# A change to a kernel

A Trainium2 kernel in raw Bass for eight cores. Each change is traced through the code before it is run; then its result is given, and at the end why.

## The inputs

From the reference program:

~~~python
D_MODEL = 1024
BATCH = 8
SEQ = 2048
DEPTH = 4
N_META = 16
EXPAND = 2
D_INNER = EXPAND * D_MODEL
POOL_WINDOWS = (2, 4, 8, 16)
N_POOL_GROUPS = len(POOL_WINDOWS)
POOL_GROUP = D_INNER // N_POOL_GROUPS
GLA_HEADS = 4
GLA_DK_TOTAL = D_INNER // 2
GLA_DK = GLA_DK_TOTAL // GLA_HEADS
GLA_DV = D_INNER // GLA_HEADS
GATE_RANK = 16
GATE_TAU = 16.0
CHUNK = 64
EPS = 1e-6
N_POOL_LAYERS = (DEPTH + 1) // 2
N_GLA_LAYERS = DEPTH // 2
GLA_IN = 2 * GLA_DK_TOTAL + 2 * D_INNER + GATE_RANK
kernel_name = "hybrid_pool_gla_meta_trunk"
def setup_inputs(seed: int = 0) -> dict:
    key = jax.random.key(seed)
    ks = jax.random.split(key, 16)
    f32 = jnp.float32
    nrm = lambda k, shape, s: jax.random.normal(k, shape, f32) * s
    return {
        "x": nrm(ks[0], (BATCH, SEQ, D_MODEL), 1.0),
        "meta": nrm(ks[1], (N_META, D_MODEL), 1.0),
        "final_norm": 1.0 + nrm(ks[2], (D_MODEL,), 0.02),
        "pool_norm": 1.0 + nrm(ks[3], (N_POOL_LAYERS, D_MODEL), 0.02),
        "pool_w_in": nrm(ks[4], (N_POOL_LAYERS, D_MODEL, 2 * D_INNER), D_MODEL ** -0.5),
        "pool_w_grp": nrm(ks[5], (N_POOL_LAYERS, N_POOL_GROUPS, POOL_GROUP, POOL_GROUP), POOL_GROUP ** -0.5),
        "pool_scale": 1.0 + nrm(ks[6], (N_POOL_LAYERS, D_INNER), 0.02),
        "pool_w_out": nrm(ks[7], (N_POOL_LAYERS, D_INNER, D_MODEL), D_INNER ** -0.5),
        "gla_norm": 1.0 + nrm(ks[8], (N_GLA_LAYERS, D_MODEL), 0.02),
        "gla_w_in": nrm(ks[9], (N_GLA_LAYERS, D_MODEL, GLA_IN), D_MODEL ** -0.5),
        "gla_w_gate2": nrm(ks[10], (N_GLA_LAYERS, GATE_RANK, GLA_DK_TOTAL), GATE_RANK ** -0.5),
        "gla_b_gate": nrm(ks[11], (N_GLA_LAYERS, GLA_DK_TOTAL), 0.1),
        "gla_head_norm": 1.0 + nrm(ks[12], (N_GLA_LAYERS, D_INNER), 0.02),
        "gla_w_out": nrm(ks[13], (N_GLA_LAYERS, D_INNER, D_MODEL), D_INNER ** -0.5),
    }
~~~

## The kernel

This version passes the check below. Parts that the changes do not touch are left out, as marked.

~~~python
from contextlib import ExitStack
import heapq
import numpy as np
import concourse.bass as bass
import concourse.mybir as mybir
from concourse.bass_utils import run_bass_kernel_spmd
F32 = mybir.dt.float32
BF16 = mybir.dt.bfloat16
AF = mybir.ActivationFunctionType
ALU = mybir.AluOpType
D = 1024
SEQ = 2048
NMETA = 16
L = SEQ + NMETA
NT = 17
DI = 2048
WINS = (2, 4, 8, 16)
EPS = 1e-6
ENGS = ("pe", "act", "dve", "pool", "sp")
class Buf:
    __slots__ = ("name", "lw", "rd", "psum", "lo", "hi", "phase", "over")
    def __init__(self, name, psum=False, lo=None, hi=None, phase=None):
        self.name = name
        self.lw = None
        self.rd = []
        self.psum = psum
        self.lo, self.hi, self.phase = lo, hi, phase
        self.over = []
class Op:
    __slots__ = ("i", "eng", "fn", "deps", "dur", "tail", "sem", "bytes", "idx", "semval", "done", "prio", "users", "nd", "vc", "start", "lat", "port", "boost", "rl")
class Prog:
    SEM = 120.0
    PE_SLACK = 200.0
    DMA_NS_PER_BYTE = 1.0 / 300.0
    DMA_FIX = 2200.0
    def __init__(self):
        self.ops = []
        self.dsems = {}
        self.boost = 0.0
        self.slack = 0.0
    def _touch(self, op, reads, writes):
        deps = {}
        def need(o, raw):
            if o is None or o is op:
                return
            deps[o.i] = deps.get(o.i, False) or raw
# ... lines 47 to 70 left out
    def _new(self, eng, fn, reads, writes, dur, tail):
        op = Op()
        op.i = len(self.ops)
        op.eng, op.fn, op.dur, op.tail = eng, fn, dur, tail
        op.sem, op.bytes, op.lat, op.port, op.boost = None, 0, 0.0, False, self.boost
        op.prio = (op.i, op.i)
        self.ops.append(op)
        self._touch(op, reads, writes)
        return op
    def op(self, eng, fn, reads, writes, dur, tail=150.0, port=False):
        o = self._new(eng, fn, reads, writes, dur, tail)
        o.port = port
        return o
    def dma(self, queue, sem, fn, reads, writes, nbytes, turn=False):
        op = self._new(queue, fn, reads, writes, 1230.0 if turn else 570.0 if queue == "pool" else 60.0, 0.0)
        op.lat = op.rl = -1300.0 if turn else 0.0
        op.sem, op.bytes = sem, 1.6 * nbytes if turn else nbytes
        if turn:
            op.lat += self.slack
        self.dsems.setdefault(sem, 0)
        return op
# ... lines 92 to 106 left out
        def release(o):
            t = 0.0
            for d in o.deps:
                do = ops[d]
                lat = self.SEM + (self.PE_SLACK if o.eng == "pe" else 0.0)
                if do.eng == o.eng and do.sem is None:
                    lat = 0.0
                t = max(t, do.done + lat)
            heapq.heappush(future[o.eng], (t, o.prio, o.i))
# ... lines 116 to 235 left out
    def emit(self, nc, E):
        esem = {e: E(nc.semaphore("s_" + e)) for e in ENGS}
        dsem = {s: E(nc.semaphore("d_" + s)) for s in self.dsems}
        block = E(nc.Block())
        def replay(e, h):
            for waits, o in self.q[e]:
                for k, v in waits.items():
                    h.wait_ge(esem[k] if k in esem else dsem[k], v)
                ins = o.fn(h)
                if ins is None:
                    continue
                if o.sem is not None:
                    ins.then_inc(dsem[o.sem], 16)
                else:
                    ins.then_inc(esem[e], 1)
        @block.tensor
        def _(h):
            replay("pe", h)
        @block.scalar
        def _(h):
            replay("act", h)
        @block.vector
        def _(h):
            replay("dve", h)
        @block.gpsimd
        def _(h):
            replay("pool", h)
        @block.sync
        def _(h):
            replay("sp", h)
def host_consts():
    c = np.zeros((128, 384), np.float32)
    c[:, 320:336] = np.tile(np.concatenate([np.triu(np.ones((16, 16), np.float32)), np.zeros((16, 16), np.float32)]), (4, 1))
    c[:, 0:128] = np.triu(np.ones((128, 128), np.float32))
    c[:, 128:256] = np.eye(128, dtype=np.float32)
    inv = np.ones((4, 16), np.float32)
    for g, w in enumerate(WINS):
        for t in range(16):
            inv[g, t] = float(w) / min(t + 1, w)
    c[:, 256:320] = inv.reshape(1, 64)
    return c
BLOCKS = [([0, 1], 0, 144)] + [([2 * k, 2 * k + 1], 144 + 256 * (k - 1), 256) for k in range(1, 8)] + [([16], 1936, 128)]
NB = len(BLOCKS)
BOOST = 8000.0
PEN = (1, 2, 3)
SLACK = 2000.0
GROUPS = (1, 3, 2, 0)
LAG = {2: 2, 4: 2, 8: 4, 16: 4}
def tile_col0(i):
    return 0 if i == 0 else NMETA + (i - 1) * 128
def free_n(ap):
    n = 1
    for s in ap.shape[1:]:
        n *= s
    return n
def build(n_layers=4):
    nc = bass.Bass("TRN2", target_bir_lowering=False, dynamic_dma_scratch_size=4096)
    dt = lambda name, shape: nc.dram_tensor(name, shape, F32, kind="ExternalInput").ap()
    x = dt("x", [128, 8 * L])
    gainT = dt("gainT", [128, 40])
    gainR = dt("gainR", [5, 1024])
    wpack = dt("wpack", [16, 128, 16384])
    vecp = dt("vecp", [128, 80])
    wglrp = dt("wglrp", [2, 128, 8 * 32])
    wg2p = dt("wg2p", [2, 128, 1024])
    cst = dt("cst", [128, 384])
    out = nc.dram_tensor("out", [128, 8 * SEQ], F32, kind="ExternalOutput").ap()
    P = Prog()
    es = ExitStack()
    E = es.enter_context
    sb = lambda name, shape, dtype: E(nc.sbuf_tensor(name, shape, dtype))
    hS = sb("h", [128, 8 * L], F32)
    h0 = hS[:, 0:8 * BLOCKS[0][2]].rearrange("p (k n) -> p k n", k=8)
    hT = [None] + [hS[:, 8 * c0:8 * (c0 + n)].rearrange("p (k n) -> p k n", n=D) for _, c0, n in BLOCKS[1:]]
    hnT = sb("hnT", [128, 8, L], BF16)
    Wt = [[sb("W%d%d" % (s, p), [128, 4096], BF16) for p in range(4)] for s in range(2)]
    tri = sb("tri", [128, 128], BF16)
    seg = sb("seg", [128, 512], BF16)
    kem = sb("kem", [128, 2, 4, 32], BF16)
    mtri = sb("mtri", [128, 16], BF16)
    ones = sb("ones", [128, 128], BF16)
    invw = sb("invw", [128, 48], F32)
    vec = sb("vec", [128, 80], F32)
    nbias = sb("nbias", [128, 16], F32)
    gT = sb("gT", [128, 40], F32)
    epsc = sb("epsc", [128, 1], F32)
    nst = sb("nst", [128, 2], F32)
    Wglr = sb("Wglr", [128, 8, 32], BF16)
    wg2 = sb("wg2", [128, 512], BF16)
    glrT = sb("glrT", [128, L], BF16)
    gB = sb("gB", [128, D], F32)
    PS = [E(nc.psum_tensor("ps%d" % i, [128, 512], F32)) for i in range(8)]
    bank = [Buf("bank%d" % i, psum=True) for i in range(8)]
    hb = [[Buf("h%d%d" % (i, k)) for k in range(max(1, BLOCKS[i][2] // 128))] for i in range(NB)]
    hnTb = [Buf("hnT%d" % i) for i in range(NT)]
    Wb = [[[Buf("W%d%d%d" % (s, p, q)) for q in range(4)] for p in range(4)] for s in range(2)]
    b_vec, b_gT = Buf("vec"), Buf("gT")
    b_glrT = [Buf("glrT%d" % i) for i in range(NB)]
    b_wglr, b_wg2 = Buf("wglr"), [Buf("wg2a"), Buf("wg2b")]
    b_gB, b_nst = Buf("gB"), [Buf("nst0"), Buf("nst1")]
    plan = [
        ("Eq", 0, F32, [128, 2, 256]), ("Ek", 2048, F32, [128, 2, 256]),
        ("qe0", 4096, BF16, [128, 2, 256]), ("qe1", 5120, BF16, [128, 2, 256]),
        ("ke0", 6144, BF16, [128, 2, 256]), ("ke1", 7168, BF16, [128, 2, 256]),
        ("kd0", 8192, BF16, [128, 2, 2, 128]), ("kd1", 9216, BF16, [128, 2, 2, 128]),
        ("vb0", 10240, BF16, [128, 512]), ("vb1", 11264, BF16, [128, 512]), ("vb2", 12288, BF16, [128, 512]),
        ("el0", 13312, F32, [128, 2, 2]), ("el1", 13344, F32, [128, 2, 2]),
        ("el2", 13376, F32, [128, 2, 2]), ("el3", 13408, F32, [128, 2, 2]),
        ("U0", 13440, F32, [128, 4, 272]), ("S0", 13440, F32, [128, 512]), ("S1", 15488, F32, [128, 512]),
        ("SB", 17792, F32, [128, 4, 272]), ("la", 17792, F32, [128, 2, 256]), ("Sb00", 19840, BF16, [128, 512]), ("Sb01", 20864, BF16, [128, 512]),
        ("sg0", 22144, F32, [128, 2, 256]), ("gs0", 22144, F32, [128, 2, 256]),
        ("sg1", 24192, F32, [128, 2, 256]), ("gs1", 24192, F32, [128, 2, 256]),
        ("Y0", 26240, BF16, [128, 4, 256]), ("sz0", 26240, BF16, [128, 4, 256]),
        ("Y1", 28288, BF16, [128, 4, 256]), ("sz1", 28288, BF16, [128, 4, 256]),
        ("Y2", 30336, BF16, [128, 4, 256]), ("sz2", 30336, BF16, [128, 4, 256]),
        ("U1", 32384, F32, [128, 4, 272]), ("onesf", 0, F32, [128, 128]), ("grow", 512, F32, [128, 1024]), ("idn", 4608, BF16, [128, 128]), ("hn2", 5120, BF16, [128, 1024]), ("hn3", 7168, BF16, [128, 1024]), ("yt", 32384, F32, [128, 4, 256]),
        ("UX0", 0, F32, [128, 1104]), ("UX1", 4416, F32, [128, 1104]), ("SA", 36736, F32, [128, 4, 272]), ("o2", 36736, BF16, [128, 4, 128]), ("o2s", 37760, F32, [128, 2, 128]),
        ("rs", 38784, F32, [128, 144]), ("os", 39360, BF16, [128, 144]), ("am0", 39808, BF16, [128, 256]),
        ("am1", 40320, BF16, [128, 256]),
        ("gs2", 32384, F32, [128, 2, 256]), ("gs3", 34432, F32, [128, 2, 256]),
        ("sq0", 36736, BF16, [128, 512]), ("y0", 37760, BF16, [128, 512]), ("y1", 38784, BF16, [128, 512]),
        ("st0", 40832, F32, [128, 1]), ("st1", 40864, F32, [128, 1]),
        ("yT00", 26240, BF16, [128, 4, 128]), ("yT01", 27264, BF16, [128, 4, 128]), ("yT10", 28288, BF16, [128, 4, 128]),
        ("yT11", 29312, BF16, [128, 4, 128]), ("yT20", 30336, BF16, [128, 4, 128]), ("yT21", 31360, BF16, [128, 4, 128]), ("Sb10", 41664, BF16, [128, 512]), ("Sb11", 42688, BF16, [128, 512]),
        ("hn0", 43712, BF16, [128, 1024]), ("hn1", 45760, BF16, [128, 1024]),
        ("sqA", 43712, F32, [128, 4, 144]), ("sqh", 41088, BF16, [128, 144]), ("sql", 41376, BF16, [128, 144]),
    ]
    ARENA = 47808
    arena = sb("arena", [128, ARENA // 4], F32)
    base = nc.sbuf_base - ARENA
    A, T = {}, {}
    for name, lo, dtype, shape in plan:
        size = (2 if dtype == BF16 else 4) * int(np.prod(shape[1:]))
        T[name] = nc.alloc_sbuf_tensor_at(name, shape, dtype, offset=base + lo)
        b = Buf(name, lo=lo, hi=lo + size)
        for c in A.values():
            if b.lo < c.hi and c.lo < b.hi:
                b.over.append(c)
                c.over.append(b)
        A[name] = b
    yTT = [nc.alloc_sbuf_tensor_at("yTT%d" % i, [128, 2, 4, 128], BF16, offset=base + 26240 + 2048 * i) for i in range(3)]
    def mm(reads, writes, lst, side=1):
        dur = 0.0
        for o_, l_, r_, st, sp_ in lst:
            dur += max(28.0, (free_n(r_) / 2.4 + 2.5) / side)
        def fn(e):
            ins = None
            for o_, l_, r_, st, sp_ in lst:
                ins = e.matmul(o_, lhsT=l_, rhs=r_, start=st, stop=sp_)
            return ins
        P.op("pe", fn, reads, writes, dur, 170.0)
    def act(reads, writes, out_, in_, func, scale=1.0, bias=0.0, psum=False):
        dur = free_n(in_) / 1.2 + (165.0 if psum else 200.0)
        for v in (scale, bias):
            if not isinstance(v, float):
                dur += 93.0
        kw = {}
        if not (isinstance(bias, float) and bias == 0.0):
            kw["bias"] = bias
        return P.op("act", lambda e: e.activation(out=out_, in_=in_, func=func, scale=scale, **kw), reads, writes, dur, 60.0)
    def dve_dur(n):
        return n / 0.96 + 150.0
    def stt(reads, writes, out_, a, s, b, op0, op1):
        P.op("dve", lambda e: e.scalar_tensor_tensor(out=out_, in0=a, scalar=s, in1=b, op0=op0, op1=op1),
             reads, writes, dve_dur(free_n(out_)) + (0.0 if isinstance(s, float) else 55.0), 40.0, not any(b_.psum for b_ in reads))
    def tt(eng, reads, writes, out_, a, b, op):
        n = free_n(out_)
        P.op(eng, lambda e: e.tensor_tensor(out=out_, in0=a, in1=b, op=op), reads, writes,
             dve_dur(n) if eng == "dve" else n * 1.95 + 180.0, 60.0, not any(b_.psum for b_ in reads))
    def copy(eng, reads, writes, out_, a):
        n = free_n(out_)
        P.op(eng, lambda e: e.tensor_copy(out=out_, in_=a), reads, writes,
             dve_dur(n) if eng == "dve" else n * 1.0 + 190.0, 60.0, eng == "pool")
    def dma(queue, sem, out_, in_, reads, writes, nbytes):
        P.dma(queue, sem, lambda q: q.dma_start(out=out_, in_=in_), reads, writes, nbytes)
    b_tri, b_iw, b_seg, b_kem, b_mtri = Buf("tri"), Buf("iw"), Buf("seg"), Buf("kem"), Buf("mtri")
    b_ones, b_eps, b_nb = Buf("ones"), Buf("eps"), Buf("nb")
    P.op("dve", lambda e: e.memset(ones[:], 1.0), [], [b_ones], 100.0)
    P.op("dve", lambda e: e.memset(epsc[:], EPS), [], [b_eps], 100.0)
    P.op("pool", lambda e: e.memset(kem[:], 0.0), [], [b_kem], 300.0)
    P.op("pool", lambda e: e.memset(seg[:], 1.0), [], [b_seg], 600.0)
    P.op("pool", lambda e: e.memset(seg[:, :].rearrange("p (s m) -> p s m", s=4)[:, :, 0:1], 0.0), [], [b_seg], 200.0)
    def warm(k):
        mm([b_ones], [bank[0]], [(PS[0][:, 0:128], ones[:], ones[:], True, True) for _ in range(k)])
    pscale = lambda j, c: vec[:, 16 * j + c:16 * j + c + 1]
    hnorm = lambda j, c: vec[:, 32 + 16 * j + c:32 + 16 * j + c + 1]
    def load_x(bi):
        tiles, c0, n = BLOCKS[bi]
        dma("pool", "x%d" % bi, hS[:, 8 * c0:8 * (c0 + n)], x[:, 8 * c0:8 * (c0 + n)], [], hb[bi], 128 * 8 * n * 4)
    units = [(li, u) for li in range(n_layers) for u in range(4)]
    def wload(ui, p, c0, c1, dst, name, bufs, after=None):
        op = P.dma("pool", name, lambda q: q.dma_start(out=dst, in_=wpack[ui][:, c0:c1]), [], bufs, 128 * (c1 - c0) * 4)
        if after is not None:
            op.deps[after.i] = True
        return op
    wg_at = {}
    pend = []
    def last_pe():
        return next(o for o in reversed(P.ops) if o.eng == "pe")
    def quarter(ui, p, c, q, dq=None):
        s = ui % 2
        d = q if dq is None else dq
        def go():
            wload(ui, p, c, c + 1024, Wt[s][p][:, 1024 * d:1024 * d + 1024], "W%d%d%d" % (s, p, d), [Wb[s][p][d]], last_pe())
        pend.append((ui, go))
    def pump(k):
        for _ in range(min(k, len(pend))):
            pend.pop(0)[1]()
    def load_unit(ui):
# ... lines 445 to 448 left out
        W = Wt[s]
        if li % 2 == 0:
            if ui == 0:
                wg_at[ui] = (Wt[1][2][:, 2048:4096], Wb[1][2][2:4])
                def piece(p, q):
                    wload(ui, p, 4096 * p + 2048 * q, 4096 * p + 2048 * q + 2048, W[p][:, 2048 * q:2048 * q + 2048],
                          "Wi%d%d" % (p, q), Wb[s][p][2 * q:2 * q + 2])
# ... lines 456 to 458 left out
                load_x(1)
                dma("pool", "cst5", T["idn"][:], cst[:, 128:256], [], [A["idn"]], 65536)
                piece(3, 1)
                load_x(2)
# ... lines 463 to 481 left out
    def defer(k, fn):
        later.append([k, fn])
    def slot():
        due = []
        for it in later:
            it[0] -= 1
            if it[0] <= 0:
                due.append(it)
        for it in due:
            later.remove(it)
        for it in due:
            it[1]()
    rot = [0]
    projs = [(0, 1, 2, 3)]
    def proj_bank():
        b = projs[0][rot[0] % len(projs[0])]
        rot[0] += 1
        return b
    orot = [0]
    outs = [(4, 5, 6)]
    def out_bank():
        b = outs[0][orot[0] % len(outs[0])]
        orot[0] += 1
        return b
    statb = [7]
    def fold(ui, part):
        s = ui % 2
        W = Wt[s]
        wg, wgb = wg_at[ui]
        WuT = W[3][:, :].rearrange("p (q fc n) -> p q fc n", q=2, fc=4)
        wgv = wg.rearrange("p (fc n) -> p fc n", fc=4)
        for mt in (2 * part, 2 * part + 1):
            b = proj_bank()
            q = mt // 4
            mm(Wb[s][3][2 * q:2 * q + 2] + wgb, [bank[b]],
               [(PS[b][:, :], WuT[:, q, fc, (mt % 4) * 128:(mt % 4 + 1) * 128], wgv[:, fc, :], fc == 0, fc == 3) for fc in range(4)])
            if ui == 0 and mt % 2:
                copy("dve", [bank[b]], [Wb[s][0][mt // 2]], W[0][:, mt * 512:(mt + 1) * 512], PS[b][:, :])
            else:
                act([bank[b]], [Wb[s][0][mt // 2]], W[0][:, mt * 512:(mt + 1) * 512], PS[b][:, :], AF.Copy, psum=True)
        if ui != 0 and part == 3:
            for q in range(4):
                quarter(ui, 2, 8192 + 1024 * q, q)
    def fold_later(ui):
        if ui < len(units) and units[ui][0] % 2 == 0:
            for part in range(4):
                defer(part + 1, lambda part=part: fold(ui, part))
    def norm1(eng="pool"):
        n = BLOCKS[0][2]
        hts = [hnTb[0], hnTb[1]]
        m = n // 2
        sqA, sqh, sql = T["sqA"], T["sqh"], T["sql"]
        hf = hnT[:, :, 0:n].bitcast(F32).rearrange("p (k a) m -> p k a m", a=2)
        qa = sqA[:, :, :].rearrange("p k (a m) -> p k a m", a=2)
        act(hb[0], [A["sqA"]], sqA[:, :, :], h0[:, 0:4, :], AF.Square)
        act(hb[0], hts, hf, h0[:, 4:8, :].rearrange("p k (a m) -> p k a m", a=2), AF.Square)
        tt(eng, [A["sqA"]] + hts, hts, hf, qa, hf, ALU.add)
        tt(eng, hts, hts, hf[:, 0:2], hf[:, 0:2], hf[:, 2:4], ALU.add)
        tt(eng, hts, hts, hf[:, 0], hf[:, 0], hf[:, 1], ALU.add)
        sh, sl = [t_[:, :].rearrange("p (a m) -> p a m", a=2) for t_ in (sqh, sql)]
        act(hts, [A["sqh"]], sh, hf[:, 0], AF.Copy)
        tt(eng, hts + [A["sqh"]], [A["sql"]], sl, hf[:, 0], sh, ALU.subtract)
    def norm2(nl):
        n = BLOCKS[0][2]
        hts = [hnTb[0], hnTb[1]]
        sqh, sql = T["sqh"], T["sql"]
        sbk = proj_bank() if statb[0] is None else statb[0]
        mm([A["sqh"], A["sql"], b_ones], [bank[sbk]], [(PS[sbk][:, 0:n], ones[:], sqh[:, 0:n], True, False),
                                                       (PS[sbk][:, 0:n], ones[:], sql[:, 0:n], False, True)])
        r = PS[sbk][:, 0:n]
        b_rb = bank[sbk]
        act([b_rb, b_eps], [b_rb], r, r, AF.Ln, scale=1.0 / D, bias=epsc[:, 0:1], psum=True)
        act([b_rb], [b_rb], r, r, AF.Exp, scale=-0.5, psum=True)
        o0 = 0 if nl < 4 else NMETA
        for kc in range(8):
            o_ = hnT[:, kc, 0:n] if nl < 4 else h0[:, kc, o0:n]
            stt(hb[0] + [b_rb, b_gT], hts if nl < 4 else hb[0], o_, h0[:, kc, o0:n], gT[:, nl * 8 + kc:nl * 8 + kc + 1], r[:, o0:n],
                ALU.mult, ALU.mult)
        if nl == 4:
            dma("sp", "out0", out[:, 0:8 * (n - NMETA)].rearrange("p (k n) -> p k n", k=8), h0[:, :, o0:n], hb[0], [], 128 * 8 * (n - NMETA) * 4)
    nrot = [0]
    def norm_t(nl, bi):
        tiles, c0, n = BLOCKS[bi]
        for k, t_ in enumerate(tiles):
            i = nrot[0]
            nrot[0] += 1
            hname = "hn%d" % (i % (4 if nl == 0 else 2))
            hn, b_hn, st, b_st = T[hname], A[hname], nst[:, i % 2:i % 2 + 1], b_nst[i % 2]
            hk, b_hk = hT[bi][:, k, :], hb[bi][k]
            P.op("act", lambda e, hn=hn, hk=hk, st=st: e.activation(out=hn[:, :], in_=hk, func=AF.Square, accum_out=st[:, 0:1]),
                 [b_hk], [b_hn, b_st], 1250.0, 60.0)
            act([b_st, b_eps], [b_st], st[:, 0:1], st[:, 0:1], AF.Ln, scale=1.0 / D, bias=epsc[:, 0:1])
            act([b_st], [b_st], st[:, 0:1], st[:, 0:1], AF.Exp, scale=-0.5)
            if nl == 4:
                stt([b_hk, b_st, b_gB], [b_hk], hk, hk, st[:, 0:1], gB[:, :], ALU.mult, ALU.mult)
                dma("sp", "out%d" % (1 + i % 4), out[:, D * (t_ - 1):D * t_], hk, [b_hk], [], 128 * D * 4)
                continue
            stt([b_hk, b_st, b_gB], [b_hn], hn[:, :], hk, st[:, 0:1], gB[:, :], ALU.mult, ALU.mult)
            c = c0 + 128 * k
            if nl == 0 and bi in PEN:
                for g in range(2):
                    b = out_bank()
                    mm([b_hn, A["idn"]], [bank[b]],
                       [(PS[b][:, 128 * q:128 * q + 128], hn[:, 512 * g + 128 * q:512 * g + 128 * q + 128], T["idn"][:, :], True, True) for q in range(4)])
                    src = PS[b][:, :].rearrange("p (q m) -> p q m", q=4)
                    if g:
                        act([bank[b]], [hnTb[t_]], hnT[:, 4 * g:4 * g + 4, c:c + 128], src, AF.Copy, psum=True)
                    else:
                        copy("dve", [bank[b]], [hnTb[t_]], hnT[:, 4 * g:4 * g + 4, c:c + 128], src)
            else:
                P.slack = SLACK
                P.dma("sp", hname, lambda q, hn=hn, c=c: q.dma_start_transpose(out=hnT[:, :, c:c + 128], in_=hn[:, :]), [b_hn], [hnTb[t_]], 262144, True)
                P.slack = 0.0
    def gain_load(nl):
        dma("sp", "gB", gB[:, :], gainR[nl:nl + 1, :].to_broadcast([128, D]), [], [b_gB], 128 * D * 4)
    def glr_block(bi):
        tiles, c0, n = BLOCKS[bi]
        b = proj_bank() if statb[0] is None else statb[0]
        mm([hnTb[t_] for t_ in tiles] + [b_wglr], [bank[b]],
           [(PS[b][32 * q:32 * q + 32, 0:n], Wglr[:, 2 * q + e_, :], hnT[:, 2 * q + e_, c0:c0 + n], e_ == 0, e_ == 1)
            for e_ in range(2) for q in range(4)], 2)
        act([bank[b]], [b_glrT[bi]], glrT[:, c0:c0 + n], PS[b][:, 0:n], AF.Copy, psum=True)
    def after_block(li, bi):
        nl = li + 1 if li + 1 < n_layers else 4
        gated = nl < n_layers and nl % 2 == 1
        if bi == 0:
            norm1()
            def rest():
                norm2(nl)
                if gated:
                    defer(2, lambda: glr_block(bi))
            defer(3, rest)
        else:
            norm_t(nl, bi)
            if gated:
                defer(4, lambda: glr_block(bi))
    def gla_consts(j):
        dma("pool", "wglr", Wglr[:, :, :], wglrp[j].rearrange("p (kc n) -> p kc n", kc=8), hb[NB - 1], [b_wglr], 128 * 8 * 32 * 4)
        for hd in range(2):
            load_wg2(j, hd)
    def load_wg2(j, hd):
        k = hd % 2
        dma("pool", "wg2%d" % k, wg2[:, k * 256:(k + 1) * 256], wg2p[j][:, hd * 256:(hd + 1) * 256], [b_wglr], [b_wg2[k]], 128 * 1024)
    def resid(Wo, wb, y, yb, lo):
        n = BLOCKS[0][2]
        w = n - lo
        for g in range(4):
            b = out_bank()
            po = PS[b][:, 0:2 * w].rearrange("p (f m) -> p f m", f=2)
            mm(yb + wb, [bank[b]],
               [(po[:, f, :], Wo[:, kc, (2 * g + f) * 128:(2 * g + f + 1) * 128], y(kc), kc == 0, kc == 3)
                for f in range(2) for kc in range(4)])
            hh = h0[:, 2 * g:2 * g + 2, lo:n]
            tt("dve", [bank[b]] + hb[0], hb[0], hh, hh, po, ALU.add)
    def resid_t(bi, Wo, wb, y, yb):
        for k in range(len(BLOCKS[bi][0])):
            for g in range(2):
                b = out_bank()
                mm(yb[k] + wb, [bank[b]], [(PS[b][:, :], y(kc, k), Wo[:, kc, 512 * g:512 * g + 512], kc == 0, kc == 3) for kc in range(4)])
                hh = hT[bi][:, k, 512 * g:512 * g + 512]
                tt("dve", [bank[b], hb[bi][k]], [hb[bi][k]], hh, hh, PS[b][:, :], ALU.add)
    def pool_layer(li, ui0):
        j = li // 2
        projs[0] = (0, 1, 2, 3)
        outs[0] = (4, 5, 6)
        statb[0] = 7
        for gi in range(4):
            ui = ui0 + gi
            u = GROUPS[gi]
            w = WINS[u]
            s = ui % 2
            W = Wt[s]
# ... lines 654 to 656 left out
            def pool_block(bi, gi=gi, ui=ui, s=s, Wo=Wo, w=w, u=u, Wc=Wc, Wz=Wz):
                tiles, c0, n = BLOCKS[bi]
                rd = [hnTb[t_] for t_ in tiles]
                run = w in (8, 16)
                Un = "U%s%d" % ("X" if run else "", (gi * NB + bi) % 2)
# ... lines 662 to 664 left out
                Y = T[Yn]
                seg_of = lambda a, m: a[:, 0:4 * m].rearrange("p (k m) -> p k m", k=4)
                if run:
                    U = seg_of(T[Un][:, 16:], e_)
# ... lines 669 to 671 left out
                def zproj(ks=(0, 1)):
                    for k in ks:
                        b = proj_bank()
                        pz = PS[b][:, 0:2 * n].rearrange("p (f m) -> p f m", f=2)
                        mm(rd + Wb[s][1][2 * k:2 * k + 2], [bank[b]],
                           [(pz[:, f, :], Wz[:, k, kc, f * 128:(f + 1) * 128], hnT[:, kc, c0:c0 + n], kc == 0, kc == 7)
                            for f in range(2) for kc in range(8)])
                        sg = T["sg%d" % k]
# ... lines 680 to 682 left out
                        act([sgb], [sgb], sg[:, :, 0:n], sg[:, :, 0:n], AF.Exp, scale=-1.0)
                        tt("dve", [bank[b], sgb], [A[Yn]], Y[:, 2 * k:2 * k + 2, 0:n], pz, sg[:, :, 0:n], ALU.mult)
                def uproj(ks=(0, 1)):
                    if 0 not in ks:
                        pass
                    elif bi == 0:
                        P.op("pool", lambda e, U=U: e.memset(U[:, :, 0:16], 0.0), [], [A[Un]], 200.0)
                    else:
                        pn = BLOCKS[bi - 1][2]
                        copy("pool", [A[Uo]], [A[Un]], U[:, :, 0:16], Up[:, :, pn:pn + 16])
                    if 0 in ks and run and bi < 2:
                        P.op("pool", lambda e: e.memset(T[Un][:, 0:16], 0.0), [], [A[Un]], 200.0)
                    for k in ks:
                        b = proj_bank()
                        pu = PS[b][:, 0:2 * n].rearrange("p (f m) -> p f m", f=2)
                        mm(rd + Wb[s][0], [bank[b]],
                           [(pu[:, f, :], Wc[:, kc, (2 * k + f) * 128:(2 * k + f + 1) * 128], hnT[:, kc, c0:c0 + n], kc == 0, kc == 7)
                            for f in range(2) for kc in range(8)])
                        for f in range(2):
                            act([bank[b], b_vec], [A[Un]], U[:, 2 * k + f, 16:16 + n], pu[:, f, :], AF.Copy,
                                scale=pscale(j, u * 4 + 2 * k + f), psum=True)
                def chain():
                    def finish():
                        if bi == 0:
                            resid(Wo, Wb[s][2], lambda kc: Y[:, kc, 0:n], [A[Yn]], 0)
                        else:
                            resid_t(bi, Wo, Wb[s][2], lambda kc, k: Y[:, kc, 128 * k:128 * k + 128], [[A[Yn]]] * 2)
                        if gi == 3:
                            after_block(li, bi)
                        if bi == NB - 1:
                            load_unit(ui + 2)
# ... lines 714 to 717 left out
                    if run:
                        fin = "SA" if bi % 2 else "SB"
                        F = seg_of(T[fin][:, :, :].rearrange("p k m -> p (k m)"), e_)
                        P.op("dve", lambda e: e.tensor_tensor_scan(
                            out=T[fin][:, :, :].rearrange("p k m -> p (k m)")[:, 0:4 * e_], data0=T[Un][:, 16:16 + 4 * e_], data1=T[Un][:, 16 - w:16 - w + 4 * e_],
                            initial=0.0, op0=ALU.add, op1=ALU.subtract), [A[Un]], [A[fin]], 4 * e_ * 2 / 0.96 + 154.0, 40.0, True)
                    for dst, src, a, d in steps if not run else []:
                        sn = Un if src == "U" else src
                        tt("pool", [A[sn]], [A[dst]], T[dst][:, :, a:e_], T[sn][:, :, a:e_], T[sn][:, :, a - d:e_ - d], ALU.add)
                        fin = dst
                    if w == 2:
                        fin = "SA" if bi % 2 else "SB"
                        tt("pool", [A[Un]], [A[fin]], T[fin][:, :, 16:e_], U[:, :, 15:e_ - 1], U[:, :, 16:e_], ALU.subtract)
                        if bi == 0:
                            P.op("pool", lambda e, fin=fin: e.memset(T[fin][:, :, 16:17], 0.0), [], [A[fin]], 200.0)
                        F = T[fin]
                        stt([A[fin], A[Yn]], [A[Yn]], Y[:, :, 0:n], F[:, :, 16:e_], 0.5, Y[:, :, 0:n], ALU.mult, ALU.mult)
                        defer(LAG[w], finish)
                        return
                    if not run:
                        F = T[fin]
                    if bi == 0:
                        iw = invw[:, u * 16 - 16:u * 16].unsqueeze(1).to_broadcast([128, 4, 16])
                        tt("dve", [A[fin], b_iw], [A[fin]], F[:, :, 16:32], F[:, :, 16:32], iw, ALU.mult)
                    stt([A[fin], A[Un]], [A[fin]], F[:, :, 16:e_], F[:, :, 16:e_], 1.0 / w, U[:, :, 16:e_], ALU.mult, ALU.subtract)
                    tt("dve", [A[fin], A[Yn]], [A[Yn]], Y[:, :, 0:n], F[:, :, 16:e_], Y[:, :, 0:n], ALU.mult)
                    defer(LAG[w], finish)
                return zproj, uproj, chain
            if li == 0 and gi == 0:
                fold(0, 0)
                fold(0, 1)
                warm(60)
                norm1("dve")
                norm2(0)
                fold(0, 2)
# ... lines 753 to 756 left out
            for bi, (zproj, uproj, chain) in enumerate(parts):
# ... lines 758 to 788 left out
                if gi == 1 and bi == 0 and li + 1 < n_layers:
                    gla_consts((li + 1) // 2)
    kds = [[[Buf("kd%d%d%d" % (p_, dc, i_)) for i_ in range(2)] for dc in range(2)] for p_ in range(2)]
    def gla_layer(li, ui0):
        j = li // 2
        last = li == n_layers - 1
        steps = [(hd, bi) for hd in range(4) for bi in range(NB)]
        NS = len(steps)
# ... lines 797 to 799 left out
        def offs_of(bi):
            tiles, c0, n = BLOCKS[bi]
            return [(t_, tile_col0(t_) - c0, NMETA if t_ == 0 else 128) for t_ in tiles]
        def tok(bi):
            return bi > 0
        def weights(hd):
            s = (ui0 + hd) % 2
            W = Wt[s]
            return s, [W[0][:, 0:2048].rearrange("p (kc n) -> p kc n", kc=8), W[0][:, 2048:4096].rearrange("p (kc n) -> p kc n", kc=8),
                       W[1][:, :].rearrange("p (kc n) -> p kc n", kc=8), W[2][:, :].rearrange("p (kc n) -> p kc n", kc=8),
                       W[3][:, :].rearrange("p (oc n) -> p oc n", oc=4)]
        def gates(k_):
            if k_ >= NS:
                return
            hd, bi = steps[k_]
            tiles, c0, n = BLOCKS[bi]
            el, b_el = T["el%d" % (k_ % 4)], A["el%d" % (k_ % 4)]
            gb = proj_bank()
            pg = PS[gb][:, 0:2 * n].rearrange("p (f m) -> p f m", f=2)
            mm([b_glrT[bi], b_wg2[hd % 2]], [bank[gb]],
               [(pg[:, dc, :], wg2[:, (hd % 2) * 256 + dc * 128:(hd % 2) * 256 + (dc + 1) * 128], glrT[:, c0:c0 + n], True, True)
                for dc in range(2)])
            for dc in range(2):
# ... lines 823 to 825 left out
            if n == 256:
                P.op("dve", lambda e: e.tensor_tensor_scan(
                    out=Eq[:, :, :].rearrange("p a b -> p (a b)"), data0=seg[:, :], data1=la[:, :, :].rearrange("p a b -> p (a b)"),
                    initial=0.0, op0=ALU.mult, op1=ALU.add), [A["la"], b_seg], [A["Eq"]], 512 * 2 / 0.96 + 154.0, 40.0, True)
            else:
                for dc in range(2):
                    for t_, o, m in offs_of(bi):
                        P.op("dve", lambda e, dc=dc, o=o, m=m: e.tensor_tensor_scan(
                            out=Eq[:, dc, o:o + m], data0=ones[:, 0:m], data1=la[:, dc, o:o + m], initial=0.0, op0=ALU.mult, op1=ALU.add),
                            [A["la"], b_ones], [A["Eq"]], m * 2 / 0.96 + 154.0, 40.0, True)
            act([A["Eq"]], [A["Ek"]], Ek[:, :, 0:n], Eq[:, :, 0:n], AF.Exp, scale=1.0 / 16)
            act([A["Eq"]], [A["Eq"]], Eq[:, :, 0:n], Eq[:, :, 0:n], AF.Exp, scale=-1.0 / 16)
            for k, (t_, o, m) in enumerate(offs_of(bi)):
                copy("pool", [A["Eq"]], [b_el], el[:, :, k:k + 1], Eq[:, :, o + m - 1:o + m])
            if bi == NB - 1 and hd < 2:
                load_wg2(j, hd + 2)
        def qk(k_, which):
# ... lines 843 to 845 left out
            s, (Wq, Wk, Wv, Wz, Wo) = weights(hd)
            tiles, c0, n = BLOCKS[bi]
            par = k_ % 2
            rd = [hnTb[t_] for t_ in tiles]
            qe, ke, kd = T["qe%d" % par], T["ke%d" % par], T["kd%d" % par]
            b_qe, b_ke = A["qe%d" % par], A["ke%d" % par]
            for dst, bd, Wm in (((ke, b_ke, Wk),), ((qe, b_qe, Wq),))[which]:
                b = proj_bank()
                pq = PS[b][:, 0:2 * n].rearrange("p (f m) -> p f m", f=2)
                mm(rd + Wb[s][0], [bank[b]],
                   [(pq[:, dc, :], Wm[:, kc, dc * 128:(dc + 1) * 128], hnT[:, kc, c0:c0 + n], kc == 0, kc == 7)
                    for dc in range(2) for kc in range(8)])
                if dst is qe:
                    stt([bank[b], A["Eq"]], [bd], qe[:, :, 0:n], pq, 0.0625, Eq[:, :, 0:n], ALU.mult, ALU.mult)
                else:
                    tt("dve", [bank[b], A["Ek"]], [bd], ke[:, :, 0:n], pq, Ek[:, :, 0:n], ALU.mult)
                    for dc in range(2):
                        if n == 256:
                            P.dma("sp", "kd%d%d" % (par, dc), lambda q, dc=dc: q.dma_start_transpose(out=kd[:, dc, :, :], in_=ke[:, dc, :]),
                                  [b_ke], b_kds[par][dc], 65536, True)
                        elif n == 144:
                            if dc == 0:
                                copy("pool", [b_ke], [b_kem], kem[:, :, :, 0:16], ke[:, :, 0:16].unsqueeze(2).to_broadcast([128, 2, 4, 16]))
                            for i_, src in enumerate((kem[:, dc, :, :].rearrange("p a b -> p (a b)"), ke[:, dc, 16:144])):
                                P.dma("sp", "kd%d%d%d" % (par, dc, i_), lambda q, dc=dc, i_=i_, src=src: q.dma_start_transpose(
                                    out=kd[:, dc, i_:i_ + 1, :], in_=src),
                                    [b_kem if i_ == 0 else b_ke], [b_kds[par][dc][i_]], 32768, True)
        def v(k_):
            hd, bi = steps[k_]
            s, (Wq, Wk, Wv, Wz, Wo) = weights(hd)
            tiles, c0, n = BLOCKS[bi]
            rd = [hnTb[t_] for t_ in tiles]
            for t_, o, m in offs_of(bi):
                b = proj_bank()
                vn = "vb%d" % (t_ % 3)
                if t_ == 0:
                    mm(rd + Wb[s][1], [bank[b]],
                       [(PS[b][32 * q:32 * q + 32, :], hnT[:, 2 * q + e_, 0:32], Wv[:, 2 * q + e_, :], e_ == 0, e_ == 1)
                        for e_ in range(2) for q in range(4)], 4)
                else:
                    mm(rd + Wb[s][1], [bank[b]],
                       [(PS[b][:, :], hnT[:, kc, c0 + o:c0 + o + 128], Wv[:, kc, :], kc == 0, kc == 7) for kc in range(8)])
                act([bank[b]], [A[vn]], T[vn][:, :], PS[b][:, :], AF.Copy, psum=True)
        def z(k_):
            hd, bi = steps[k_]
            s, (Wq, Wk, Wv, Wz, Wo) = weights(hd)
            tiles, c0, n = BLOCKS[bi]
            rd = [hnTb[t_] for t_ in tiles]
            if tok(bi):
                for k in range(len(tiles)):
                    b = proj_bank()
                    o = 128 * k
                    mm(rd + Wb[s][2], [bank[b]], [(PS[b][:, :], hnT[:, kc, c0 + o:c0 + o + 128], Wz[:, kc, :], kc == 0, kc == 7) for kc in range(8)])
                    gn = "gs%d" % (2 * ((bi + 1) % 2) + k)
                    gs, gsb = T[gn][:, :, :].rearrange("p a b -> p (a b)"), A[gn]
                    act([bank[b]], [gsb], gs, PS[b][:, :], AF.Exp, scale=-1.0, psum=True)
                    act([gsb], [gsb], gs, gs, AF.Ln, bias=1.0)
                    act([gsb], [gsb], gs, gs, AF.Exp, scale=-1.0)
                    tt("dve", [bank[b], gsb], [gsb], gs, PS[b][:, :], gs, ALU.mult)
                return
            sz, b_sz = T["sz%d" % (k_ % 3)], A["sz%d" % (k_ % 3)]
            for k in range(2):
                b = proj_bank()
                pz = PS[b][:, 0:2 * n].rearrange("p (f m) -> p f m", f=2)
                mm(rd + Wb[s][2], [bank[b]],
                   [(pz[:, f, :], Wz[:, kc, (2 * k + f) * 128:(2 * k + f + 1) * 128], hnT[:, kc, c0:c0 + n], kc == 0, kc == 7)
                    for f in range(2) for kc in range(8)])
                gs, gsb = T["gs%d" % k], A["gs%d" % k]
                act([bank[b]], [gsb], gs[:, :, 0:n], pz, AF.Exp, scale=-1.0, psum=True)
                act([gsb], [gsb], gs[:, :, 0:n], gs[:, :, 0:n], AF.Ln, bias=1.0)
                act([gsb], [gsb], gs[:, :, 0:n], gs[:, :, 0:n], AF.Exp, scale=-1.0)
                tt("dve", [bank[b], gsb], [b_sz], sz[:, 2 * k:2 * k + 2, 0:n], pz, gs[:, :, 0:n], ALU.mult)
        def att(k_):
            hd, bi = steps[k_]
            tiles, c0, n = BLOCKS[bi]
            par = k_ % 2
            qe, ke, am, b_am = T["qe%d" % par], T["ke%d" % par], T["am%d" % par], A["am%d" % par]
# ... lines 923 to 926 left out
            if n == 256:
                tt("dve", [bank[3], b_tri], [b_am], am[:, 0:n].rearrange("p (t m) -> p t m", t=2), PS[3][:, 0:n].rearrange("p (t m) -> p t m", t=2),
                   tri[:, :].unsqueeze(1).to_broadcast([128, 2, 128]), ALU.mult)
            else:
                for t_, o, m in todo:
                    mk, b_mk = (mtri, b_mtri) if t_ == 0 else (tri, b_tri)
                    tt("dve", [bank[3], b_mk], [b_am], am[:, o:o + m], PS[3][:, o:o + m], mk[:, 0:m], ALU.mult)
        def core(k_, k):
            hd, bi = steps[k_]
# ... lines 936 to 943 left out
            if tok(bi):
                sn = ["Sb%d%d" % ((t_ + 1) % 2, dc) for dc in range(2)]
                mm([A[vn], b_am, b_qe] + [A[x] for x in sn], [bank[5]],
                   [(PS[5][:, :], am[:, o:o + 128], vb[:, :], True, False)]
                   + [(PS[5][:, :], qe[:, dc, o:o + 128], T[sn[dc]][:, :], False, dc == 1) for dc in range(2)])
                st, b_st = T["st%d" % k], A["st%d" % k]
                P.op("act", lambda e: e.activation(out=T["sq0"][:], in_=PS[5][:, :], func=AF.Square, accum_out=st[:, 0:1]),
                     [bank[5]], [A["sq0"], b_st], 800.0, 60.0)
                act([b_st, b_eps], [b_st], st[:, 0:1], st[:, 0:1], AF.Ln, scale=1.0 / 512, bias=epsc[:, 0:1])
                act([b_st], [b_st], st[:, 0:1], st[:, 0:1], AF.Exp, scale=-0.5)
                gn = "gs%d" % (2 * ((bi + 1) % 2) + k)
                y, b_y = T["y%d" % k], A["y%d" % k]
                stt([bank[5], b_st, A[gn]], [b_y], y[:, :], PS[5][:, :], st[:, 0:1], T[gn][:, :, :].rearrange("p a b -> p (a b)"), ALU.mult, ALU.mult)
                yn = "yT%d%d" % (k_ % 3, k)
                if last and k_ == NS - 1:
# ... lines 959 to 964 left out
            if not (last and t_ == 0):
# ... lines 966 to 973 left out
                mm([A[vn], b_am, b_qe] + ([A[x] for x in sn] if t_ > 0 else []), [bank[5]], lst)
                act([bank[5]], [A["o2"]], o2[:, :, 0:m], po, AF.Square, psum=True)
                tt("dve", [bank[5], b_sz], [A["yt"]], yt[:, :, o:o + m], po, sz[:, :, o:o + m], ALU.mult)
                tt("pool", [A["o2"]], [A["o2s"]], o2s[:, :, 0:m], o2[:, 0:2, 0:m], o2[:, 2:4, 0:m], ALU.add)
                tt("pool", [A["o2s"]], [A["os"]], os[:, o:o + m], o2s[:, 0, 0:m], o2s[:, 1, 0:m], ALU.add)
        def kv(k_, k):
            hd, bi = steps[k_]
# ... lines 981 to 988 left out
            for dc in range(2):
# ... lines 990 to 993 left out
                if t_ == 0:
                    copy("dve", [bank[b]], [b_S], S[:, :], PS[b][:, :])
                else:
                    pe_, pk_, pb_ = prev_el[0]
                    stt([bank[b], b_S, pb_], [b_S], S[:, :], S[:, :], pe_[:, dc, pk_:pk_ + 1], PS[b][:, :], ALU.mult, ALU.add)
                act([b_S, b_el], [A[sn]], T[sn][:, :], S[:, :], AF.Copy, scale=el[:, dc, k:k + 1])
            prev_el[0] = (el, k, b_el)
        def scale(k_):
            hd, bi = steps[k_]
            if tok(bi):
                return
            tiles, c0, n = BLOCKS[bi]
            lo = NMETA if last and bi == 0 else 0
            sz, b_sz = T["sz%d" % (k_ % 3)], A["sz%d" % (k_ % 3)]
# ... lines 1008 to 1010 left out
            act([A["rs"]], [A["rs"]], rs[:, lo:n], rs[:, lo:n], AF.Exp, scale=-0.5)
            tt("pool", [A["yt"], A["rs"]], [b_sz], sz[:, :, lo:n], yt[:, :, lo:n],
               rs[:, lo:n].unsqueeze(1).to_broadcast([128, 4, n - lo]), ALU.mult)
        gates(0)
        qk(0, 0)
# ... lines 1016 to 1022 left out
        for k_, (hd, bi) in enumerate(steps):
# ... lines 1024 to 1026 left out
            if bi == 0:
                s = ui % 2
                for q in range(4):
                    wo = Wt[s][3][:, 1024 * q:1024 * q + 1024]
                    P.op("dve", lambda e, wo=wo, q=q, hd=hd: e.tensor_scalar(out=wo, in0=wo, scalar1=hnorm(j, hd * 4 + q), scalar2=None, op0=ALU.mult),
                         [Wb[s][3][q], b_vec], [Wb[s][3][q]], 450.0, 40.0)
            slot()
# ... lines 1034 to 1063 left out
            if last and k_ == NS - 2:
                dma("pool", "cst5", T["idn"][:], cst[:, 128:256], [], [A["idn"]], 65536)
            pump(2)
            if bi == 4:
                assert len([x for x in pend if x[0] == ui + 1]) <= 8
                fold_later(ui + 1)
            if bi == NB - 1:
                assert not pend
    P.op("act", lambda e: e.activation(out=epsc[:], in_=epsc[:], func=AF.Copy), [b_eps], [b_eps], 100.0)
    dma("sp", "gT", gT[:], gainT[:, :], [], [b_gT], 20480)
    dma("sp", "vec", vec[:], vecp[:, :], [], [b_vec], 40960)
    dma("sp", "cst3", invw[:], cst[:, 272:320], [], [b_iw], 24576)
    dma("sp", "grow", T["grow"][0:1, :], gainR[0:1, :], [], [A["grow"]], 4096)
    P.op("dve", lambda e: e.memset(T["onesf"][0:1, :], 1.0), [], [A["onesf"]], 150.0)
    for g in range(2):
        mm([A["onesf"], A["grow"]], [bank[4 + g]], [(PS[4 + g][:, :], T["onesf"][0:1, :], T["grow"][0:1, 512 * g:512 * g + 512], True, True)], 0.25)
        copy("dve", [bank[4 + g]], [b_gB], gB[:, 512 * g:512 * g + 512], PS[4 + g][:, :])
    warm(100)
    load_unit(0)
    dma("pool", "cst2", tri[:], cst[:, 0:128], hb[NB - 1], [b_tri], 65536)
    dma("pool", "cst4", mtri[:], cst[:, 320:336], hb[NB - 1], [b_mtri], 8192)
    P.op("dve", lambda e: e.tensor_scalar(out=nbias[:], in0=vec[:, 64:80], scalar1=-1.0, scalar2=None, op0=ALU.mult),
         [b_vec] + hb[3], [b_nb], 100.0)
    load_unit(1)
# ... lines 1088 to 1106 left out
_NC_CACHE = {}
def prep_inputs(x, meta, final_norm, pool_norm, pool_w_in, pool_w_grp, pool_scale, pool_w_out,
# ... lines 1109 to 1114 left out
    for li in range(4):
        j = li // 2
        for gi in range(4):
            W = wp[4 * li + gi]
# ... lines 1119 to 1152 left out
    for b in range(xs.shape[0]):
        full = np.concatenate([mt, xs[b]], axis=0)
        parts = [full[0:BLOCKS[0][2]].T.reshape(8, 128, -1).transpose(1, 0, 2).reshape(128, -1)]
        parts += [full[c0:c0 + n].reshape(n // 128, 128, D).transpose(1, 0, 2).reshape(128, -1) for _, c0, n in BLOCKS[1:]]
        xr.append(np.ascontiguousarray(np.concatenate(parts, axis=1)))
    return shared, xr
def tokens_of(o):
    n0 = BLOCKS[0][2] - NMETA
    first = o[:, 0:8 * n0].reshape(128, 8, n0).transpose(2, 1, 0).reshape(n0, D)
    rest = o[:, 8 * n0:].reshape(128, -1, D).transpose(1, 0, 2).reshape(SEQ - n0, D)
    return np.concatenate([first, rest], axis=0)
def kernel(x, meta, final_norm, pool_norm, pool_w_in, pool_w_grp, pool_scale, pool_w_out,
           gla_norm, gla_w_in, gla_w_gate2, gla_b_gate, gla_head_norm, gla_w_out, _n_layers=4, _cores=8):
    shared, xr = prep_inputs(x, meta, final_norm, pool_norm, pool_w_in, pool_w_grp, pool_scale, pool_w_out,
                             gla_norm, gla_w_in, gla_w_gate2, gla_b_gate, gla_head_norm, gla_w_out)
    if _n_layers not in _NC_CACHE:
        _NC_CACHE[_n_layers] = build(_n_layers)
    nc = _NC_CACHE[_n_layers]
    in_maps = [dict(shared, x=xr[b]) for b in range(_cores)]
    res = run_bass_kernel_spmd(nc, in_maps, core_ids=list(range(_cores)))
    return np.stack([tokens_of(res.results[b]["out"]) for b in range(_cores)], axis=0)
~~~

## The check

Each version is built for the chip and then run in the instruction-level simulator with its race detector on. The run must end, and the outputs must be finite and agree with the reference within bounds. A version can fail by a data race, a semaphore race, a deadlock, NaN or inf, wrong values, a read of memory that it has not written, or a refusal by the build. The simulator fills memory that was never written with NaN and refuses most reads of bytes that still belong to an earlier tile. The race detector takes semaphore waits and drains, with what follows from them, as order. Queue order serves between TensorE's matmuls and transposes, except in the row-tile case below; on another engine it does not order a compute instruction's write after an earlier compute instruction's read, whatever the distance. It also counts as data races, when nothing orders them, two engines on one PSUM bank and 32-partition quadrant, reads included; two matmuls from different row tiles of one tiling mode into one bank and quadrant; and two Pool instructions in which different Q7 cores both read or both write the same 16 partitions, the cores being counted from each operand's start partition. A wait on an engine's compute instruction covers its earlier compute instructions. Most reads of SBUF or PSUM bytes last written under another tensor's name are refused, padding included.

## Change 1, to the kernel above

~~~diff
--- before.py
+++ after.py
@@ -319,7 +319,7 @@
     nbias = sb("nbias", [128, 16], F32)
     gT = sb("gT", [128, 40], F32)
     epsc = sb("epsc", [128, 1], F32)
-    nst = sb("nst", [128, 2], F32)
+    nst = sb("nst", [128, 6], F32)
     Wglr = sb("Wglr", [128, 8, 32], BF16)
     wg2 = sb("wg2", [128, 512], BF16)
     glrT = sb("glrT", [128, L], BF16)
@@ -332,7 +332,7 @@
     b_vec, b_gT = Buf("vec"), Buf("gT")
     b_glrT = [Buf("glrT%d" % i) for i in range(NB)]
     b_wglr, b_wg2 = Buf("wglr"), [Buf("wg2a"), Buf("wg2b")]
-    b_gB, b_nst = Buf("gB"), [Buf("nst0"), Buf("nst1")]
+    b_gB, b_nst = Buf("gB"), [Buf("nst%d" % i) for i in range(6)]
     plan = [
         ("Eq", 0, F32, [128, 2, 256]), ("Ek", 2048, F32, [128, 2, 256]),
         ("qe0", 4096, BF16, [128, 2, 256]), ("qe1", 5120, BF16, [128, 2, 256]),
@@ -566,18 +566,22 @@
             i = nrot[0]
             nrot[0] += 1
             hname = "hn%d" % (i % (4 if nl == 0 else 2))
-            hn, b_hn, st, b_st = T[hname], A[hname], nst[:, i % 2:i % 2 + 1], b_nst[i % 2]
+            hn, b_hn, st, b_st = T[hname], A[hname], nst[:, i % 6:i % 6 + 1], b_nst[i % 6]
             hk, b_hk = hT[bi][:, k, :], hb[bi][k]
-            P.op("act", lambda e, hn=hn, hk=hk, st=st: e.activation(out=hn[:, :], in_=hk, func=AF.Square, accum_out=st[:, 0:1]),
-                 [b_hk], [b_hn, b_st], 1250.0, 60.0)
+            c = c0 + 128 * k
+            P.op("act", lambda e, c=c, hk=hk, st=st: e.activation(out=hnT[:, :, c:c + 128], in_=hk.rearrange("p (k m) -> p k m", k=8), func=AF.Square, accum_out=st[:, 0:1]),
+                 [b_hk], [hnTb[t_], b_st], 1250.0, 60.0)
             act([b_st, b_eps], [b_st], st[:, 0:1], st[:, 0:1], AF.Ln, scale=1.0 / D, bias=epsc[:, 0:1])
             act([b_st], [b_st], st[:, 0:1], st[:, 0:1], AF.Exp, scale=-0.5)
             if nl == 4:
-                stt([b_hk, b_st, b_gB], [b_hk], hk, hk, st[:, 0:1], gB[:, :], ALU.mult, ALU.mult)
+                if t_ <= 14:
+                    P.op("pool", lambda e, hk=hk, st=st: e.scalar_tensor_tensor(out=hk, in0=hk, scalar=st[:, 0:1], in1=gB[:, :], op0=ALU.mult, op1=ALU.mult),
+                         [b_hk, b_st, b_gB], [b_hk], 2400.0, 60.0, True)
+                else:
+                    stt([b_hk, b_st, b_gB], [b_hk], hk, hk, st[:, 0:1], gB[:, :], ALU.mult, ALU.mult)
                 dma("sp", "out%d" % (1 + i % 4), out[:, D * (t_ - 1):D * t_], hk, [b_hk], [], 128 * D * 4)
                 continue
             stt([b_hk, b_st, b_gB], [b_hn], hn[:, :], hk, st[:, 0:1], gB[:, :], ALU.mult, ALU.mult)
-            c = c0 + 128 * k
             if nl == 0 and bi in PEN:
                 for g in range(2):
                     b = out_bank()
~~~

### Trace

1. Hunks in order.
   - `nst` grows from [128, 2] to [128, 6] F32, 8 to 24 bytes per partition.
   - `b_nst` grows from two Bufs to six.
   - In `norm_t` the statistic slot becomes `i % 6`.
   - The Square writes its elementwise result to `hnT[:, :, c:c + 128]` (BF16, 8×128) instead of `hn`. Its input is viewed as 8×128 and its write list is `[hnTb[t_], b_st]`.
   - For `nl == 4` and `t_ <= 14` the final multiply moves to Pool as `scalar_tensor_tensor`. Tiles 15 and 16 stay on DVE.
   - `c` is computed earlier.

2. Space, since SBUF looks full. Per partition:
   - h 8·2064·4 = 66048, hnT 33024, W 8·8192 = 65536: 164608.
   - tri 256, seg 1024, kem 512, mtri 32, ones 256, invw 192, vec 320, nbias 64, gT 160: 167424.
   - epsc 4, which is 32 if padded. nst is 24, also 32 if padded: 167488.
   - Wglr 512, wg2 1024, glrT 4128, gB 4096: 177248.
   - arena 47808: 225056.

   The page on SBUF in the Trainium skill gives 224 KiB = 229376 active. Less the 4096 scratch set in `bass.Bass(...)` and small reserves, about 225,100 remains, so only some tens of bytes are spare. At 32-byte granularity the growth is nil; unpadded it is 16. It fits. `base = nc.sbuf_base - ARENA` follows the allocation, so the aliases stay inside the arena.

3. Statistic slots. Two tiles per block, starting at block 1: `i` = 0, 1 use columns 0, 1; `i` = 5 uses 5; `i` = 6 returns to 0. Each column has its own Buf in the lists of Square, Ln, Exp and the multiply. On reuse, the Square at `i` = 6 writes `b_nst[0]`, whose last reader is the multiply at `i` = 0. That reader is now DVE or Pool, and it carries `b_st` in its reads. The body of `_touch` is left out, but the lists given to it name every access.

4. Shapes of the Square. `hT[bi][:, k, :]` is [128, 1024], and `rearrange("p (k m) -> p k m", k=8)` gives [128, 8, 128] contiguous. `hnT[:, :, c:c + 128]` is [128, 8, 128] with element steps 2064 and 1. For t_ = 16, c = 1936 and the end is 2064 = L, in bounds. For t_ = 1, is `norm_t` ever called? `BLOCKS[0]` takes tiles 0 and 1 and goes to `norm1`. The first norm_t tile is t_ = 2, at c = 144. The columns touched are exactly that tile's.

5. Does the accumulator still cover all 1024 elements? The Trainium skill's page on activation tables says the accumulator output adds the fp32 results along the free dim. It does not spell out a two-dimensional free pattern. The instruction is one pass over 1024 elements with one [128, 1] output, so the natural result is one sum over the whole pass. A small doubt stays.

6. Does the junk in `hnT` destroy live data? For nl 1..3, `after_block` comes from `finish` of `gi == 3` (or the last head). The old code already overwrote the same tile's columns from the transpose in the same `norm_t` call, with `[hnTb[t_]]` in its writes. The new write precedes it in program order by only a few ops of that call, so it meets the same earlier readers through `hnTb[t_]`. The true values follow from the transposing DMA (writes `[hnTb[t_]]`) or, for `nl == 0 and bi in PEN`, from the two copies. Together these cover kc 0..3 and 4..7 at `c:c + 128`, all 8 chunks. The junk is fully replaced before `glr_block` or a projection reads it.

7. For nl = 4 the write to `hnT` is new. Remaining readers of block bi would be `qk`, `v` and `z` of the last head at that block, all needed before its residual. With hd = 3 there is no later head. `v` at t_ == 0 reads columns 0:32, outside every norm_t tile. Later blocks read their own columns. `hnTb[t_]` is in the write list, so TensorE's reads come before the ACT write. No printed line reads the tile afterwards.

8. `hn`. The ACT write is gone, and the multiply on DVE is now its first writer: `[b_hn], hn[:, :]`, all 1024 columns. The transpose reads `hn[:, :]` after that, under the same name, so no unwritten byte is read. The reuse of `hn0` waits on the earlier DMA's read through `b_hn`. Overlaps of `hn2`/`hn3` with qe/ke and of `hn0` with `sqA` go through `over`, which is built from `plan`, and the write still names `b_hn`.

9. ACT write against the transposing DMA on the same bytes. The DMA reads `hn`, written by DVE after Exp, which follows the Square, and it also has `hnTb[t_]` as a write-write dependency. For PEN blocks the DVE and ACT copies come after the matmuls that read `b_hn`. Ordered.

10. The Pool multiply. Operands: `hk` F32 SBUF, `st` [128, 1] SBUF, `gB` SBUF; no PSUM. Reads `[b_hk, b_st, b_gB]`, write `[b_hk]`. The Square's read of `hk` on ACT comes before the in-place write, both by `b_hk` and by the statistic. The store on sp names `b_hk`, so it waits for Pool. `st` and `hk` are bound in the lambda's defaults. All operands start at partition 0, so core k touches 16k..16k+15 in each instruction; two neighbouring Pool instructions do not cross cores. `replay("pool", h)` increments `esem["pool"]` for it, as for `tensor_tensor`.

11. Is `scalar_tensor_tensor` an operation Pool may run? The printed kernel uses `tensor_tensor`, `tensor_copy` and `memset` on Pool, and every printed `scalar_tensor_tensor` is on DVE. The Trainium skill lists `tensor_tensor` and others for GPSIMD and does not say whether this one, with a pointer scalar, is accepted. No printed line settles it. If it is refused, the refusal comes at the build, before anything runs.

12. Waiting cycles. Dependencies point only to earlier ops, and `go` and the DMAs keep their order rules. `schedule` is left out. The last Pool multiply, t_ = 14, depends on ACT and DVE work that needs nothing later from Pool.

13. Weighing. Memory ordering closes through `hnTb[t_]`, `b_hn`, `b_st` and `b_hk`, space closes, and the arithmetic is unchanged. The riskiest new memory access is the junk write into `hnT`, closed by `[hnTb[t_], b_st]` and the full overwrite behind it. The open point is Pool's acceptance of the fused instruction; if the version fails, a build refusal is the likeliest form. The forecast leans to a pass.

Verdict before the run: it passes the check (chance of passing: 62 in 100).

### Result

The version was refused by the build.

~~~text
ValueError: I-25923: Engine Pool is invalid for TensorScalarPtr instruction. Must be DVE. A scalar_tensor_tensor runs only on the Vector engine (DVE), and the compiler refuses the program. Use nc.vector.scalar_tensor_tensor
  line 260, in emit: @block.gpsimd
  line 262, in _: replay("pool", h)
  line 244, in replay: ins = o.fn(h)
  line 578, in <lambda>: P.op("pool", lambda e, hk=hk, st=st: e.scalar_tensor_tensor(out=hk, in0=hk, scalar=st[:, 0:1], in1=gB[:, :], op0=ALU.mult, op1=ALU.mult),
~~~

## Trying a fix

Step 11 left this open: `scalar_tensor_tensor` becomes the `TensorScalarPtr` instruction that I-25923 refuses on Pool, from the `t_ <= 14` branch. No other printed line does so. ACT can scale by `st`, as `kv` does by `el`; Pool keeps the gain as `tensor_tensor`.

~~~diff
--- before.py
+++ after.py
@@ -576,6 +576,6 @@
             if nl == 4:
                 if t_ <= 14:
-                    P.op("pool", lambda e, hk=hk, st=st: e.scalar_tensor_tensor(out=hk, in0=hk, scalar=st[:, 0:1], in1=gB[:, :], op0=ALU.mult, op1=ALU.mult),
-                         [b_hk, b_st, b_gB], [b_hk], 2400.0, 60.0, True)
+                    act([b_hk, b_st], [b_hk], hk, hk, AF.Copy, scale=st[:, 0:1])
+                    tt("pool", [b_hk, b_gB], [b_hk], hk, hk, gB[:, :], ALU.mult)
                 else:
                     stt([b_hk, b_st, b_gB], [b_hk], hk, hk, st[:, 0:1], gB[:, :], ALU.mult, ALU.mult)
~~~

Both instructions have printed precedents on their engines, and the product keeps its order: row scale, then gain. `b_st` and `b_hk` order the scale after Exp and Square, the Pool multiply after the scale, and the store after Pool. No space is added. The remaining risk is what the refusal hid: the Square's three-dimensional output into `hnT` with one accumulator, and a left-out scheduler that now places one more ACT operation per tile. Chance of passing: 85 in 100.

The patched version passed the check.

The run confirms that the build accepts the split and that the check passes; it was not run on a chip. It does not test other hunks alone. The patch cures the fault: no printed Pool operation is fused now. Given up is Pool's row scale, which ACT does in an added pass. The forecast's "one more ACT operation per tile" holds for tiles 2 to 14 only; tiles 15 and 16 keep `stt`.

## Why change 1 failed

The rule that decides the case is that a `scalar_tensor_tensor` runs only on the Vector engine. It comes from the build's message. The kernel's code agrees with it without proving it: before the change, the final multiply went through `stt`, which always issues on `"dve"`. That fixed engine was the protection, and the direct `P.op("pool", ...)` passed it by.

On a chip. The build refuses this version, so no program exists and nothing reaches a chip.

The trace in hindsight. Step 11 met the deciding place and left it open: "No printed line settles it". Step 13 then leaned to a pass, although a refusal of this kind does not depend on the schedule. Step 10 had checked memory, dependencies and core mapping for that Pool op, none of which bears on whether the engine has the instruction.

The warning was printed: `tt` and `copy` take an `eng` argument, while `stt` fixes `"dve"`, and the printed Pool compute ops are `memset`, `tensor_tensor` and `tensor_copy`. This does not prove the rule, but it made the new pairing of engine and instruction the main risk.

Step 10 also says "two neighbouring Pool instructions do not cross cores" from the new op's operands alone, without listing its Pool neighbours.

Step 3 says "Two tiles per block, starting at block 1", but the last entry of `BLOCKS` holds only tile 16, so one norm covers 15 tiles; the reuse of each slot after six tiles is unaffected.

Step 12 says that dependencies point only to earlier ops. `_touch` is partly left out, so that is an inference. The space sum in step 2 recounts correctly: 225056 bytes.

The passing run of the patched version is in line with the memory ordering that steps 6 to 9 argue for the `hnT` write, but it does not test that hunk by itself.

To carry over. When a change moves an instruction to another engine, check that the engine accepts it before tracing its buffers; a `scalar_tensor_tensor` must be on DVE, while the plain `tensor_tensor` multiply of the patch passes on Pool.
